# A change to a kernel

A Trainium2 kernel in raw Bass. Each change is traced through the code before it is run; then its result is given, and at the end why.

## The inputs

From the reference program:

~~~python
D_MODEL = 1024
BATCH = 1
SEQ = 128
DEPTH = 2
DEC_BATCH = 1
DEC_SEQ = 512
PAST_LEN = 128
GRID_W = 64
N_EVEN = (DEPTH + 1) // 2
N_ODD = DEPTH // 2
NA_HEADS = 8
NA_HEAD_DIM = 64
NA_ROWS = 8
NA_COLS = 16
MLA_HEADS = 8
MLA_Q_RANK = 384
MLA_KV_RANK = 256
MLA_NOPE_DIM = 64
MLA_ROPE_DIM = 32
MLA_V_DIM = 64
RET_HEADS = 4
RET_DK = D_MODEL // RET_HEADS
RET_DV = 2 * D_MODEL // RET_HEADS
RET_CHUNK = 128
FFN_DIM = ((8 * D_MODEL // 3 + 127) // 128) * 128
N_MOD = 9
Q_BLOCK = 128
ROPE_BASE = 10000.0
EPS = 1e-6
NA_WIDTH = NA_HEADS * NA_HEAD_DIM
MLA_OUT = MLA_HEADS * MLA_V_DIM
EVEN_IN = 3 * NA_WIDTH + MLA_Q_RANK + MLA_KV_RANK + MLA_ROPE_DIM
RET_IN = 2 * RET_HEADS * RET_DK + 3 * RET_HEADS * RET_DV
kernel_name = 'hybrid_diffusion_na_mla_retention_step'
_drawn_inputs = setup_inputs
def setup_inputs(seed: int = 0) -> dict:
    key = jax.random.key(seed)
    ks = iter(jax.random.split(key, 32))
    f32 = jnp.float32
    D = D_MODEL
    def nrm(shape, scale):
        return jax.random.normal(next(ks), shape, f32) * scale
    base_decay = jnp.log(1.0 - 2.0 ** (-5.0 - jnp.arange(RET_HEADS, dtype=f32)))
    return {
        'x_prompt': nrm((BATCH, SEQ, D), 1.0),
        'x_sample': nrm((DEC_BATCH, DEC_SEQ, D), 1.0),
        'c': nrm((DEC_BATCH, D), 1.0),
        'cache_na_k': nrm((DEC_BATCH, N_EVEN, PAST_LEN, NA_HEADS, NA_HEAD_DIM), 1.0),
        'cache_na_v': nrm((DEC_BATCH, N_EVEN, PAST_LEN, NA_HEADS, NA_HEAD_DIM), 1.0),
        'cache_mla_ckv': nrm((DEC_BATCH, N_EVEN, PAST_LEN, MLA_KV_RANK), 1.0),
        'cache_mla_krope': nrm((DEC_BATCH, N_EVEN, PAST_LEN, MLA_ROPE_DIM), 1.0),
        'state_ret': nrm((DEC_BATCH, N_ODD, 2, RET_HEADS, RET_DK, RET_DV), 0.5),
        'c_ctx': nrm((D,), 1.0),
        'norm_g': 1.0 + nrm((DEPTH, 3, D), 0.05),
        'ada_w': nrm((DEPTH, D, N_MOD * D), 0.5 * D ** -0.5),
        'ada_b': nrm((DEPTH, N_MOD * D), 0.02),
        'ffn_w13': nrm((DEPTH, 2, D, 2 * FFN_DIM), D ** -0.5),
        'ffn_w2': nrm((DEPTH, 2, FFN_DIM, D), FFN_DIM ** -0.5),
        'mix_w_in': nrm((N_EVEN, D, EVEN_IN), D ** -0.5),
        'mla_q_norm': 1.0 + nrm((N_EVEN, MLA_Q_RANK), 0.05),
        'mla_kv_norm': 1.0 + nrm((N_EVEN, MLA_KV_RANK), 0.05),
        'mla_w_uq': nrm((N_EVEN, MLA_Q_RANK, MLA_HEADS * (MLA_NOPE_DIM + MLA_ROPE_DIM)), MLA_Q_RANK ** -0.5),
        'mla_w_ukv': nrm((N_EVEN, MLA_KV_RANK, MLA_HEADS * (MLA_NOPE_DIM + MLA_V_DIM)), MLA_KV_RANK ** -0.5),
        'na_rpb': nrm((N_EVEN, NA_HEADS, 2 * NA_ROWS - 1, 2 * NA_COLS - 1), 0.05),
        'mix_w_out': nrm((N_EVEN, NA_WIDTH + MLA_OUT, D), (NA_WIDTH + MLA_OUT) ** -0.5),
        'ret_w_in': nrm((N_ODD, D, RET_IN), D ** -0.5),
        'ret_log_decay': base_decay[None, None, :] * (1.0 + nrm((N_ODD, 2, RET_HEADS), 0.1)),
        'ret_w_out': nrm((N_ODD, RET_HEADS * RET_DV, D), (RET_HEADS * RET_DV) ** -0.5),
        'final_norm_g': 1.0 + nrm((D,), 0.05),
    }
def setup_inputs(seed=0):
    import zlib
    import numpy as np
    out = dict(_drawn_inputs(seed))
    spreads = {}
    factors = {'cache_na_k': 3.336,
     'cache_mla_ckv': 6.46,
     'cache_mla_krope': 8.0,
     'mla_q_norm': 8.0,
     'na_rpb': 64.0}
    for name, (base, spread) in spreads.items():
        noise = np.random.default_rng([zlib.crc32(name.encode()), seed]).standard_normal(out[name].shape)
        drawn = base * np.exp(spread * noise) if base else spread * noise
        out[name] = __import__('jax').numpy.asarray(drawn.astype(out[name].dtype))
    for name, factor in factors.items():
        out[name] = (out[name] * factor).astype(out[name].dtype)
    return out
~~~

## The kernel

This version passes the check below. Parts that the changes do not touch are left out, as marked.

~~~python
import math
from contextlib import ExitStack
import numpy as np
import concourse.bass as bass
from concourse import mybir
D = 1024
P = 128
KD = D // P
NCTX, NLAT, PAST = 128, 512, 128
T = NCTX + NLAT
HT = T // 2
NT = T // P
# ... lines 13 to 59 left out
NA_OUT = [6, 1]
# ... lines 61 to 113 left out
    slot, after = {}, {}
# ... lines 115 to 152 left out
def ctx_of(ap):
    return ap[:, 0:NCTX]
def lat_of(ap):
    return ap[:, NCTX:T]
def by_rows(ap):
    return ap.rearrange("p (r c) -> p r c", c=GRID_W)
def by_columns(ap):
    return ap.rearrange("p (c r) -> p r c", r=ROWS)
def build(nc, a):
# ... lines 162 to 164 left out
    with ctx:
# ... lines 166 to 224 left out
        g2f = place("g2", 6 * 2 * T, f32r)
        g2 = g2f.rearrange("p (k s t) -> p k s t", k=6, s=2)
# ... lines 227 to 265 left out
        cqr = place("cqr", 3 * T, at=em_at).rearrange("p (k t) -> p k t", k=3)
        ckvr = place("ckvr", 2 * (PAST + T), at=em_at + 3 * T * 4).rearrange("p (k t) -> p k t", k=2)
# ... lines 268 to 276 left out
        cq2 = h2
        ckv2 = h2f[:, 3 * 2 * T:3 * 2 * T + 4 * (PAST + T)].rearrange("p (k s t) -> p k s t", k=2, s=2)
# ... lines 279 to 291 left out
        rq = over("rq", 2 * T, e_end).rearrange("p (k t) -> p k t", k=2)
        rk_at = el[0]
        rk = over("rk", 2 * T, e_end).rearrange("p (k t) -> p k t", k=2)
        rqd = place("rqd", 4 * 2 * P, at=rk_at).rearrange("p (a k c) -> p a k c", a=4, k=2)
        el[0] = e_at
        rsx = over("rsx", 2 * DV, crow_at)
        rst = over("rst", 2 * 2 * DV, crow_at).rearrange("p (s c) -> p s c", s=2)
        rat = over("rat", 2 * NT * P, crow_at).rearrange("p (s t c) -> p s t c", s=2, t=NT)
        ron = over("ron", 2 * DV, crow_at).rearrange("p (a c) -> p a c", a=2)
        rtab = over("rtab", 4 * P, crow_at).rearrange("p (a c) -> p a c", a=4)
        rcon = over("rcon", 6 * P, crow_at).rearrange("p (a c) -> p a c", a=6)
        rpos = over("rpos", 8, crow_at)
        rtmp = rope_tmp
        ps = ctx.enter_context(nc.psum_tensor("ps", [P, 8, 512], fp32))
        def pair(i, half=HT):
            return bank2(i)[:, 512 - half:512 + half]
        def pair_half(i, k, half=HT):
            return ps[:, 2 * i, 512 - half:512] if k == 0 else ps[:, 2 * i + 1, 0:half]
        def bank2(i):
            return ps[:, 2 * i:2 * i + 2, :].rearrange("p b c -> p (b c)")
        names = {}
        def sem(name):
            names[name] = ctx.enter_context(nc.semaphore(name))
            return names[name]
        wt_load = [sem(f"wt_load{i}") for i in range(RING)]
        wt_hi, wt_lo = sem("wt_hi"), sem("wt_lo")
        wt_free = sem("wt_free")
        cc_ld, const_ld = sem("cc_ld"), sem("const_ld")
        x_ld = [sem(f"x_ld{i}") for i in range(KD // 2)]
        sc_done = sem("sc_done")
# ... lines 322 to 328 stand in the diff
        up_free = sem("up_free")
        g_hi = sem("g_hi")
        g_lo = sem("g_lo")
        x_upd = sem("x_upd")
        sq_done, sq_add, st_mm = sem("sq_done"), sem("sq_add"), sem("st_mm")
        x_h0, dn_half = sem("x_h0"), sem("dn_half")
        n_var, n_pow, n_diag, n_rb = sem("n_var"), sem("n_pow"), sem("n_diag"), sem("n_rb")
        n_u, h_hi, h_lo = sem("n_u"), sem("h_hi"), sem("h_lo")
        h_odd, h_sum, h_val = sem("h_odd"), sem("h_sum"), sem("h_val")
        left_hi, left_lo, left_free, left_sum = sem("left_hi"), sem("left_lo"), sem("left_free"), sem("left_sum")
        p_copied, u2_done, v_done = sem("p_copied"), sem("u2_done"), sem("v_done")
        c12_done, c21_done, c22_done = sem("c12_done"), sem("c21_done"), sem("c22_done")
        silu_half, g1_done, g_half = sem("silu_half"), sem("g1_done"), sem("g_half")
        t_val, t_hi, t_lo = sem("t_val"), sem("t_hi"), sem("t_lo")
        t_neg, t_sub = sem("t_neg"), [sem(f"t_sub{v}") for v in range(3)]
        dve_step = sem("dve_step")
        pool_step = sem("pool_step")
        em_ev, em_kr, v_mm, v_ev = sem("em_ev"), sem("em_kr"), sem("v_mm"), sem("v_ev")
        em_ld, em_ld2, em_ld3, em_ld4 = sem("em_ld"), sem("em_ld2"), sem("em_ld3"), sem("em_ld4")
        esq_done, est_mm = sem("esq_done"), sem("est_mm")
        e_var, e_pow, e_diag, e_rb = sem("e_var"), sem("e_pow"), sem("e_diag"), sem("e_rb")
        c_n, c_hi, c_lo = sem("c_n"), sem("c_hi"), sem("c_lo")
        s_mm, s_neg, s_exp, s_p = sem("s_mm"), sem("s_neg"), sem("s_exp"), sem("s_p")
        t_mm, t_ev, pv_mm = sem("t_mm"), sem("t_ev"), sem("pv_mm")
        o_hi, o_lo = sem("o_hi"), sem("o_lo")
        rows_ld = [sem("rows_ld0"), sem("rows_ld1")]
        bias_rdy, pad_done = sem("bias_rdy"), sem("pad_done")
        mp_mm = sem("mp_mm")
        kb_rope, q_rope, mq_ev, mk_ev = sem("kb_rope"), sem("q_rope"), sem("mq_ev"), sem("mk_ev")
        vb_mm, vb_ev = sem("vb_mm"), sem("vb_ev")
# ... lines 359 to 477 left out
        def _(pool):
# ... lines 479 to 515 left out
            def low_part(nn, h, k):
                pool.wait_ge(h_hi, chunk(nn, h, k))
                value = h_value(h, k) if nn in NORM_BEFORE else half_of(tmp_u[:, k % 4, :], h)
                pool.tensor_tensor(half_of(h2[:, k, 1, :], h), value,
                                   half_of(h2[:, k, 0, :], h).bitcast(fp32), ALU.subtract).then_inc(h_odd, 1)
# ... lines 521 to 532 left out
                for b in range(ADA_AT[q] + ahead, ADA_AT[q] + ADA_FFN[q]):
                    condition_load(b)
            def t_lows(q):
                for v in range(3):
                    pool.wait_ge(t_neg, 3 * q + v + 1)
                    pool.dma_start(t_part(v, 1), tsum[v], accum_op=ALU.add).then_inc(t_sub[v], 16)
            for b in range(2):
                pool.dma_start(ada1[b], a["ada"][2 * b:2 * b + 2].rearrange("b p c -> p b c")).then_inc(ada1_load[b], 16)
            norm_pow(0)
            pool.wait_ge(ada_mm, 2)
            row_load(crow)
            for h in range(2):
                for k in (1, 3, 5, 7):
                    low_part(0, h, k)
            ffn_conditions(0)
            pool.wait_ge(wt_free, done(pair_block(0, LAST, ROUNDS[LAST] - 1) + 1))
            row_load(crow_em)
            for b in range(2):
                condition_load(ADA_FFN[0] + b)
            norm_pow(1)
            for b in range(2, ADA_EM):
                condition_load(ADA_FFN[0] + b)
            pool.wait_ge(e_var, 1)
            pool.tensor_tensor(nrs[:, 0:2 * NT], nvar[:, 0:2 * NT], mhalf[:, 0:2 * NT], ALU.pow).then_inc(e_pow, 1)
            pool.wait_ge(h_lo, 16)
            pool.wait_ge(h_odd, 16)
            steps = 0
            pool.wait_ge(ada_op, worked(ADA_FFN[0] + ADA_EM - 1))
            for buf in bias:
                for at, cols in ((NA_BIAS[1], 192), (NA_BIAS[2], 256), (NA_BIAS[4], 192)):
# ... lines 563 to 568 stand in the diff
                    if h >= 1:
                        pool.wait_ge(bias_rdy, h)
                    rows_load(h + 1)
                if h >= 2:
                    pool.wait_ge(s_neg, 5 * (h - 2) + 4)
                pool.wait_ge(rows_ld[h % 2], 16 * (h // 2 + 1))
                r3 = rows[:, h % 2, :].rearrange("p (n r) -> p n r", r=ROWS)
                for b, n0, n1, m0 in ((1, 8, 32, 0), (2, 0, 32, 24), (4, 0, 24, 56)):
                    n = n1 - n0
                    dst = bias[h % 2][:, NA_BIAS[b]:NA_BIAS[b] + n * ROWS].rearrange("p (n r) -> p n r", r=ROWS)
                    ins = pool.tensor_tensor(dst, r3[:, n0:n1, :],
# ... lines 580 to 585 stand in the diff
            row_load(crow)
            norm_pow(2)
            ffn_conditions(1)
            norm_pow(3)
            ffn_conditions(2)
            norm_pow(4)
            pool.wait_ge(r_ld, 48)
            for hd in range(RH):
                pool.wait_ge(r_tab, 4 * hd + 2)
                for s in range(2):
                    pool.tensor_tensor(rtab[:, s, :], rtab[:, s, :], rcon[:, 2 + s, :], ALU.mult).then_inc(r_tabm, 1)
                lat = 0
                for i, (t, s, reads, makes) in enumerate(STEPS):
                    g = NSTEP * hd + i
                    if reads:
                        def q_decay(j, tt, ss):
                            if j == 0:
                                pool.wait_ge(r_tab, 4 * hd + 4)
                                pool.wait_ge(r_rope, 4 * hd + 4)
                                pool.wait_ge(r_kt, NT * (hd + 1))
                                pool.wait_ge(r_at, NT * (hd + 1))
                            if j >= 4:
                                pool.wait_ge(r_omm, NSTEP * hd + 2 + j - 4 + 1)
                            pool.tensor_tensor(rqd[:, j % 4, :, :], rq[:, :, tt * P:(tt + 1) * P],
                                               rtab[:, 2 + ss:3 + ss, :].to_broadcast([P, 2, P]),
                                               ALU.mult).then_inc(r_qd, 1)
                        if lat == 0:
                            for j in range(2):
                                q_decay(j, STEPS[2 + j][0], STEPS[2 + j][1])
                        if lat + 2 < 8:
# ... lines 616 to 641 left out
        def _(act):
            def split(n, slot=None):
# ... lines 644 to 647 left out
                act.activation(w2[:, slot_of(n), 0, :], raw_of("w", n), ACT.Copy).then_inc(wt_hi, 1)
            def split_in(q, n):
# ... lines 650 to 652 left out
                act.activation(w2[:, slot_of(n), 0, 0:cols], raw_of("w", n)[:, 0:cols], ACT.Copy).then_inc(wt_hi, 1)
            def left_high(q, f, n, m):
                if 1 <= m <= 4:
                    act.wait_ge(left_sum, 4 * seventh(q, f) + m)
                    act.activation(left(q, f, m, 0), left_value(q, f, m), ACT.Copy).then_inc(left_hi, 1)
# ... lines 658 to 661 left out
                act.activation(left(q, f, m, 0), quarter(b, half), ACT.Copy).then_inc(left_hi if m == 0 else wt_hi, 1)
            def t_high(q, v):
                act.wait_ge(t_val, t_first(q) + 1 + v)
                if v < 3:
                    act.activation(t_part(v, 0), tsum[v], ACT.Copy)
                else:
                    act.activation(h2[:, 0:4, 0, HT:T], tscr, ACT.Copy).then_inc(t_hi, 1)
            def t_negative(q, v):
                act.activation(t_part(v, 1), tsum[v], ACT.Copy, scale=-1.0).then_inc(t_neg, 1)
# ... lines 671 to 690 left out
            def norm_tail(nn, ready, l, s, second=lambda: None, third=lambda: None):
# ... lines 692 to 697 left out
                for h in range(2):
                    for k in range(KD if l is not None else 0):
                        act.wait_ge(n_u, chunk(nn, h, k))
                        if nn in NORM_BEFORE:
# ... lines 702 to 705 left out
                            act.wait_ge(h_val, 16 * NORM_BEFORE.index(nn) + 8 * h + k + 1)
                            act.activation(half_of(h2[:, k, 0, :], h), h_value(h, k), ACT.Copy).then_inc(h_hi, 1)
# ... lines 708 to 714 left out
                        if odd:
                            ins.then_inc(h_sum, 1)
                            act.wait_ge(h_sum, 8 * (nn == 4) + 4 * h + k // 2 + 1)
                            ins = act.activation(half_of(h2[:, k, 0, :], h), half_of(tmp_u[:, k % 4, :], h), ACT.Copy)
# ... lines 719 to 725 left out
            def first_result(sg, s):
                act.wait_ge(left_free, 5 * sg + 1)
                act.activation(swu[:, s, :], ps[:, 4 * s, 0:HT], ACT.Copy).then_inc(p_copied, 1)
            def second_result(sg, s):
# ... lines 730 to 732 left out
                act.activation(swu[:, 2, :], ps[:, 4 * s + 2, 0:HT], ACT.Copy).then_inc(p_copied, 1)
            def first_pairs(q, r, u):
# ... lines 735 to 760 left out
                act.activation(g2[:, u, 0, :], tmp_g[:, u % 2, :], ACT.Copy).then_inc(g_hi, 1)
# ... lines 762 to 776 left out
            def seven_products(q, r, u):
# ... lines 778 to 781 left out
                def first_half_high(f, u):
                    act.wait_ge(up_free, FT * q + f + 3)
                    act.activation(g2[:, u, 0, 0:HT], tmp_g[:, u % 2, 0:HT], ACT.Copy).then_inc(g_half, 1)
# ... lines 785 to 815 left out
                act.activation(g2[:, u, 0, HT:T], tmp_g[:, s, HT:T], ACT.Copy).then_inc(g_half, 1)
# ... lines 817 to 861 left out
            for j in range(2):
                act.wait_ge(ada_op, 16 * (j + 1))
                act.activation(acc[0:2, j, :], bank2(j)[0:2, :], ACT.Copy).then_inc(ada_rowc, 1)
# ... lines 865 to 877 left out
            act.dma_start(ckvr[:, :, 0:PAST], a["cache_ckv"]).then_inc(em_ld2, 16)
            for e in range(13):
# ... lines 880 to 883 left out
                if 5 <= e < 9:
                    act.activation(qz[2 * (e - 5)][0:64], src[0:64], ACT.Copy, scale=NAD ** -0.5)
                    act.activation(qz[2 * (e - 5) + 1][64:128], src[64:128], ACT.Copy, scale=NAD ** -0.5
                                   ).then_inc(em_ev, 1)
                else:
                    dst = cqr[:, e, :] if e < 3 else ckvr[:, e - 3, PAST:] if e < 5 else ka[:, e - 9, PAST:]
                    act.activation(dst, src, ACT.Copy).then_inc(em_ev, 1)
                j = e - 5
                if 0 <= j < 5:
# ... lines 893 to 895 left out
                    src = cqr[:, j, :] if j < 3 else ckvr[:, j - 3, PAST:]
                    act.activation(esq[:, j % 2, :], src, ACT.Square).then_inc(esq_done, 1)
            act.wait_ge(em_ev, 13)
            for e in range(4):
                act.dma_start(a["new_k"][:, e], ctx_of(ka[:, e, PAST:])).then_inc(out_done, 16)
# ... lines 901 to 908 left out
            for j in range(2):
                act.dma_start(a["new_ckv"][:, j], ctx_of(ckvr[:, j, PAST:])).then_inc(em_ld4, 16)
            def latent_hi(j):
                if j < 3:
                    act.activation(ctx_of(cq2[:, j, 0, :]), ctx_of(cqr[:, j, :]), ACT.Copy)
                    act.activation(by_rows(lat_of(cq2[:, j, 0, :])), by_columns(lat_of(cqr[:, j, :])), ACT.Copy
                                   ).then_inc(c_hi, 1)
                else:
                    act.activation(ckv2[:, j - 3, 0, :], ckvr[:, j - 3, :], ACT.Copy).then_inc(c_hi, 1)
            def exp_unit(g, na):
                h, b = UNITS[g % NU]
                act.wait_ge(s_neg, g + 1)
                nk = keys_of(b, na)
                if na and b:
                    act.activation(sbs[g % 3][:, 0:nk], sbs[g % 3][:, 0:nk], ACT.Exp, bias=negmax[:, g % 3:g % 3 + 1],
                                   scale=-1.0, accum_out=rsum[:, g % 3:g % 3 + 1]).then_inc(s_exp, 1)
                else:
                    if g >= 3:
                        act.wait_ge(t_mm, g - 2)
                    act.activation(sbs[g % 3][:, 0:nk], score_bank(g)[:, 0:nk], ACT.Exp,
                                   bias=negmax[:, g % 3:g % 3 + 1],
                                   scale=1.0 if na else (NOPE + ROPE) ** -0.5,
                                   accum_out=rsum[:, g % 3:g % 3 + 1]).then_inc(s_exp, 1)
            def pt_evac(g):
                h, b = UNITS[g % NU]
                act.wait_ge(t_mm, g + 1)
                if g >= 5:
                    act.wait_ge(pv_mm, g - 4)
                if b == 0:
                    act.activation(pt_ctx, turned(g)[:, 0:P], ACT.Copy).then_inc(t_ev, 1)
                else:
# ... lines 940 to 950 stand in the diff
                if p == 0:
                    act.wait_ge(wt_free, done(n0 + 21))
                act.activation(lat_of(g2[:, p, 0, :]), ps[:, 6, :], ACT.Copy)
                act.activation(ctx_of(g2[:, p, 0, :]), ps[:, 7, 0:P], ACT.Copy).then_inc(o_hi, 1)
            exp_unit(0, True)
            act.wait_ge(em_kr, 1)
            for t in range(len(V_AT)):
                if t < len(V_AT) - 1:
                    act.wait_ge(v_mm, t + 1)
                else:
                    act.wait_ge(wt_free, done(n0 + 17))
                if t == 2:
                    act.activation(va_na[6][64:128], ps[64:128, V_BANK[t], :], ACT.Copy)
                if t == 4:
                    act.activation(va_na[7][0:64], ps[0:64, V_BANK[t], :], ACT.Copy)
                act.activation(va_ctx if t == 0 else va_na[V_OF[t]], ps[:, V_BANK[t], :], ACT.Copy
                               ).then_inc(v_ev, 1)
            act.wait_ge(v_ev, 1)
            act.dma_start(a["new_v"], va_ctx).then_inc(out_done, 16)
            for g in range(NU):
                if g:
# ... lines 972 to 985 stand in the diff
            act.wait_ge(out_done, 16 * 6)
            act.wait_ge(c_lo, 5)
            for h in range(MLH):
                act.dma_start(kb[h][64:96, 0:PAST], a["cache_kr"]).then_inc(em_ld4, 16)
            split(n0 + 22 + LEAD, (n0 + 22 + LEAD) % RING)
            for t in range(6):
                if t < 5:
                    act.wait_ge(vb_mm, t + 1)
                else:
                    act.wait_ge(wt_free, done(n0 + 22))
                act.activation(va[:, t, :], ps[:, 2 + t, :], ACT.Copy).then_inc(vb_ev, 1)
            for p in range(4):
                n = n0 + 23 + p
                split(n + LEAD, (n + LEAD) % RING)
                for hh in range(2):
                    act.wait_ge(mp_mm, 2 * p + hh + 1)
                    act.activation(qb[0:NOPE, 2 * p + hh, :], pair((3 * p + hh) % 4)[0:NOPE], ACT.Copy
                                   ).then_inc(mq_ev, 1)
                act.wait_ge(wt_free, done(n))
                for hh in range(2):
                    act.activation(kb[2 * p + hh][0:NOPE, :],
                                   pair((3 * p + 2) % 4, (PAST + T) // 2)[NOPE * hh:NOPE * hh + NOPE], ACT.Copy
                                   ).then_inc(mk_ev, 1)
            for g in range(NU, 2 * NU):
                exp_unit(g, False)
                if g > NU:
                    pt_evac(g - 1)
                    if g % 10 == 1 and g > NU + 1:
                        o_part((g - NU) // 10 - 1, 4)
# ... lines 1015 to 1058 left out
            for hd in range(RH):
# ... lines 1060 to 1063 left out
                for t in range(NT):
                    act.activation(rv[:, t, :], ps[:, H.v_banks[t], :], ACT.Copy).then_inc(r_ev, 1)
                act.wait_ge(r_tab, 4 * hd + 4)
                for s in range(2):
                    for u in range(4):
                        lead((H.gb if s else H.gf) + u)
                        for t in RET_KT[u] if s == 0 else ():
                            act.wait_ge(r_kt, NT * hd + t + 1)
                            for d in range(2):
                                ins = act.activation(rkt[:, d, t, :], ps[:, 5 + t % 3, 0:DK], ACT.Copy,
# ... lines 1074 to 1092 left out
                act.activation(g2[:, 0:4, 0, 0:NCTX], ps[:, 0, :].rearrange("p (j t) -> p j t", j=4), ACT.Copy)
                for j in range(4):
                    act.wait_ge(r_yt, 4 * hd + j + 1)
                    act.activation(lat_of(g2[:, j, 0, :]), ps[:, 4 + j, :], ACT.Copy).then_inc(o_hi, 1)
# ... lines 1097 to 1109 left out
        def _(dve):
            steps = [0]
            def link(ins):
                steps[0] += 1
                ins.then_inc(dve_step, 1)
                dve.wait_ge(dve_step, steps[0])
            def split(n):
                if n < NBLOCKS:
                    dve.wait_ge(wt_hi, n + 1)
                    slot, cols = slot_of(n), block_cols(n)
                    dve.tensor_tensor(w2[:, slot, 1, 0:cols], raw_of("w", n)[:, 0:cols],
                                      w2[:, slot, 0, 0:cols].bitcast(fp32), ALU.subtract).then_inc(wt_lo, 1)
# ... lines 1122 to 1136 left out
            def ada_out(j):
                dve.wait_ge(ada_op, worked(KD * (j - 1) - 1))
                dst, b = mod[:, j, :, :], adab[:, j, :].rearrange("p (m o) -> p m o", o=1)
                link(dve.tensor_tensor(dst, acol[:, :, 0:2], b.to_broadcast([P, KD, 2]), ALU.add))
# ... lines 1141 to 1162 left out
            def norm_scale(l, s):
                dve.wait_ge(ada_ev, NMOD * l + 3 * s + 2 if l or s else 1)
                link(dve.tensor_scalar(amul, mod[:, NMOD * l + 3 * s + 1], 1.0, None, ALU.add))
                link(dve.tensor_tensor(amul, amul, gcol[:, 3 * l + s, :].rearrange("p (m o) -> p m o", o=1)
                                       .to_broadcast([P, KD, 2]), ALU.mult))
            def half_lines(nn, h, l, s, after):
                xn = x_cols if nn < 2 else x
                dve.wait_ge(n_rb, 2 * nn + h + 1)
                for k in range(KD + 2):
                    if k < KD:
                        if k >= 4 and nn in NORM_BEFORE:
                            dve.wait_ge(h_val, 16 * NORM_BEFORE.index(nn) + 8 * h + k - 3)
                        elif k >= 4:
                            low_done(dve, nn, h, k - 4)
                        for c0, c1, st in half_parts(h):
                            ins = dve.scalar_tensor_tensor(tmp_u[:, k % 4, c0:c1], xn[:, k, c0:c1], amul[:, k, st:st + 1],
                                                           pair(2)[:, c0:c1], ALU.mult, ALU.mult)
                        ins.then_inc(n_u, 1)
                    if k >= 2 and k % 2 == 0:
                        dve.wait_ge(h_hi, chunk(nn, h, k - 2))
                        if nn in NORM_BEFORE:
                            ins = dve.tensor_tensor(half_of(h2[:, k - 2, 1, :], h), h_value(h, k - 2),
                                                    half_of(h2[:, k - 2, 0, :], h).bitcast(fp32), ALU.subtract)
                        for c0, c1, st in half_parts(h) if nn not in NORM_BEFORE else ():
                            ins = dve.scalar_tensor_tensor(h2[:, k - 2, 1, c0:c1], tmp_u[:, (k - 2) % 4, c0:c1],
                                                           mod[:, NMOD * l + 3 * s, k - 2, st:st + 1],
                                                           h2[:, k - 2, 0, c0:c1].bitcast(fp32), ALU.add, ALU.subtract)
# ... lines 1190 to 1200 left out
            def add_half(m, h, pr, g, count):
# ... lines 1202 to 1204 left out
                for c0, c1, st in half_parts(h):
                    ins = dve.scalar_tensor_tensor(xn[:, m, c0:c1], pair(pr)[:, c0:c1], g[:, m, st:st + 1],
# ... lines 1207 to 1219 left out
            def add_to_x(m, pr, g, count):
# ... lines 1221 to 1223 left out
                for part, st in ((ctx_of, 0), (lat_of, 1)):
                    ins = dve.scalar_tensor_tensor(part(xn[:, m, :]), part(pair(pr)),
                                                   g[:, m, st:st + 1], part(xn[:, m, :]), ALU.mult, ALU.add)
                ins.then_inc(x_upd, 1)
            def add_by_rows(m, pr, g, count):
                dve.wait_ge(x_upd, count - 1)
                dve.scalar_tensor_tensor(ctx_of(x[:, m, :]), ctx_of(pair(pr)), g[:, m, 0:1], ctx_of(x_cols[:, m, :]),
                                         ALU.mult, ALU.add)
                dve.scalar_tensor_tensor(by_rows(lat_of(x[:, m, :])), by_columns(lat_of(pair(pr))), g[:, m, 1:2],
                                         by_columns(lat_of(x_cols[:, m, :])), ALU.mult, ALU.add).then_inc(x_upd, 1)
# ... lines 1234 to 1237 left out
            def left_second_sum(q, f, n):
# ... lines 1239 to 1241 left out
                dve.tensor_tensor(left_value(q, f, 2), left_value(q, f, 1), quarter(n, 0), ALU.subtract
                                  ).then_inc(left_sum, 1)
            def left_fourth_sum(q, f, n):
                wait_slot(dve, q, product(q, f, 3))
                dve.wait_ge(left_sum, 4 * seventh(q, f) + 2)
                dve.tensor_tensor(left_value(q, f, 3), quarter(n, 1), left_value(q, f, 2), ALU.subtract
                                  ).then_inc(left_sum, 1)
            def left_third_sum(q, f, n):
                wait_slot(dve, q, product(q, f, 4))
                dve.tensor_tensor(left_value(q, f, 4), quarter(n + 1, 0), quarter(n, 0), ALU.subtract
                                  ).then_inc(left_sum, 1)
            def left_low(q, f, n, m):
                sg = seventh(q, f)
                hi, lo = left(q, f, m, 0).bitcast(fp32), left(q, f, m, 1)
                if m >= 5:
                    dve.wait_ge(wt_hi, n + m - 4)
                    dve.tensor_tensor(lo, quarter(n + m - 5, 1), hi, ALU.subtract).then_inc(wt_lo, 1)
# ... lines 1259 to 1262 left out
                dve.tensor_tensor(lo, left_value(q, f, m) if m else quarter(n, 0), hi, ALU.subtract).then_inc(left_lo, 1)
            def t_values(q):
# ... lines 1265 to 1269 left out
                dve.tensor_tensor(tsum[0], t1, t3, ALU.subtract).then_inc(t_val, 1)
# ... lines 1271 to 1273 left out
                dve.tensor_tensor(tsum[1], t2, tsum[0], ALU.subtract).then_inc(t_val, 1)
                dve.wait_ge(t_val, t_first(q) + 2)
                dve.tensor_tensor(tsum[2], t3, tsum[1], ALU.subtract).then_inc(t_val, 1)
                for k in range(4, KD):
                    low_done(dve, nn, 0, k)
                dve.tensor_tensor(tscr, tscr, tsum[1], ALU.subtract).then_inc(t_val, 1)
            def t_low(q):
                dve.wait_ge(t_hi, q + 1)
                dve.tensor_tensor(h2[:, 0:4, 1, HT:T], tscr, h2[:, 0:4, 0, HT:T].bitcast(fp32), ALU.subtract
                                  ).then_inc(t_lo, 1)
            def first_pairs(q, r, u):
# ... lines 1285 to 1311 left out
                dve.tensor_tensor(g2[:, u, 1, :], tmp_g[:, u % 2, :], g2[:, u, 0, :].bitcast(fp32), ALU.subtract
# ... lines 1313 to 1333 left out
            def seven_products(q, r, u):
# ... lines 1335 to 1359 left out
                def first_half_low(f, u):
                    dve.wait_ge(g_half, 2 * seventh(q, f) + 2)
                    dve.tensor_tensor(g2[:, u, 1, 0:HT], tmp_g[:, u % 2, 0:HT], g2[:, u, 0, 0:HT].bitcast(fp32),
                                      ALU.subtract).then_inc(g_lo, 1)
# ... lines 1364 to 1410 left out
                dve.tensor_tensor(g2[:, u, 1, HT:T], tmp_g[:, s, HT:T], g2[:, u, 0, HT:T].bitcast(fp32), ALU.subtract)
# ... lines 1412 to 1415 left out
            def ffn(q, l, s):
                nn, n0, xb = NORM_AFTER[q], down_block(q, LAST, 0), FFN_X[q] + 8 * LAST
                for r, nf in enumerate(ROUNDS):
# ... lines 1419 to 1423 left out
                    if r == 0:
                        ada_blocks(ADA_GATE[q])
                        dve.wait_ge(ada_ev, NMOD * l + 3 * s + 3)
                        link(dve.tensor_scalar(gate, mod[:, NMOD * l + 3 * s + 2], 0.5, None, ALU.mult))
# ... lines 1428 to 1540 left out
                    split(n0 + e + LEAD)
                    ada_blocks(2 if e <= KD else 1 if e < 10 else 0, crow_em)
                if e <= NAH:
                    h = e - 1
                    dve.memset(qz[h][64:128] if h % 2 == 0 else qz[h][0:64], 0.0)
            dve.wait_ge(ada_op, worked(ADA_FFN[0] + ADA_EM - 1))
            dve.memset(va_na[6][0:64], 0.0)
            dve.memset(va_na[7][64:128], 0.0).then_inc(pad_done, 1)
            dve.wait_ge(est_mm, 5)
            dve.tensor_scalar(nvar[:, 0:NT], ps[:, 6, 0:NT], 1.0 / QR, EPS, ALU.mult, ALU.add)
            dve.tensor_scalar(nvar[:, NT:2 * NT], ps[:, 6, 8:8 + NT], 1.0 / KVR, EPS, ALU.mult, ALU.add
                              ).then_inc(e_var, 1)
            rstd_diag(NT, 1, e_var, e_pow, e_diag, 0)
            split(n0 + 12 + LEAD)
            dve.wait_ge(e_rb, 1)
            for j in range(3):
                dve.scalar_tensor_tensor(cqr[:, j, :], cqr[:, j, :], gq[:, j:j + 1], pair(3),
                                         ALU.mult, ALU.mult).then_inc(c_n, 1)
            rstd_diag(NT, 1, e_var, e_pow, e_diag, NT)
            split(n0 + 13 + LEAD)
            dve.wait_ge(wt_free, done(n0 + 13))
            dve.wait_ge(e_rb, 2)
            for j in range(2):
                dve.scalar_tensor_tensor(ckvr[:, j, PAST:], ckvr[:, j, PAST:], gq[:, 3 + j:4 + j],
                                         pair(3), ALU.mult, ALU.mult).then_inc(c_n, 1)
            pk = pair(EM_PAIR[13])
            dve.tensor_tensor(rope_tmp[0:32], lat_of(pk[96:128]), rope_mla[96:128], ALU.mult)
            link(dve.tensor_tensor(rope_mla[0:32], lat_of(pk[64:96]), rope_mla[64:96], ALU.mult))
            link(dve.tensor_tensor(rope_mla[0:32, :], rope_mla[0:32, :], rope_tmp[0:32, :], ALU.add))
            dve.tensor_copy(rope_mla[32:64, 0:P], ctx_of(pk[64:96])).then_inc(em_kr, 1)
# ... lines 1571 to 1586 stand in the diff
                nm = negmax[:, g % 3:g % 3 + 1]
                src = score_bank(g)
                if na and b:
                    dve.wait_ge(bias_rdy, h + 1)
                    if g >= 3:
                        dve.wait_ge(t_mm, g - 2)
                    nk, at = keys_of(b, na), NA_BIAS[b]
                    dve.tensor_tensor_reduce(sbs[g % 3][:, 0:nk], src[:, 0:nk], bias[h % 2][:, at:at + nk], -1.0, -NEG,
                                             ALU.add, ALU.min, nm).then_inc(s_neg, 1)
                elif na:
                    dve.tensor_reduce(nm, src[:, 0:P], AX.X, ALU.max, negate=True).then_inc(s_neg, 1)
                else:
                    nk = keys_of(b, na)
                    link(dve.tensor_reduce(nm, src[:, 0:nk], AX.X, ALU.max, negate=True))
                    dve.tensor_scalar(nm, nm, (NOPE + ROPE) ** -0.5, None, ALU.mult).then_inc(s_neg, 1)
            def normalise(g):
                h, b = UNITS[g % NU]
                nk = keys_of(b, g < NU)
                dve.wait_ge(s_exp, g + 1)
                c = g % 3
# ... lines 1607 to 1620 stand in the diff
                                  lat_of(g2[:, p, 0, :]).bitcast(fp32), ALU.subtract)
                dve.tensor_tensor(ctx_of(g2[:, p, 1, :]), ps[:, 7, 0:P],
                                  ctx_of(g2[:, p, 0, :]).bitcast(fp32), ALU.subtract).then_inc(o_lo, 1)
            scores(0, True)
            for g in range(NU):
# ... lines 1626 to 1638 stand in the diff
                dve.wait_ge(wt_free, done(n0 + 18 + j))
                for m in (2 * j, 2 * j + 1):
                    add_by_rows(m, (m + 1) % 4, mod[:, 5], EM_X + m + 1)
            split(n0 + 22 + LEAD)
            dve.wait_ge(em_ld4, 32)
            dve.wait_ge(out_done, 16 * 6)
            for h in range(MLH):
                dve.tensor_copy(lat_of(kb[h][64:96, PAST:]), rope_mla[0:32])
                dve.tensor_copy(ctx_of(kb[h][64:96, PAST:]), rope_mla[32:64, 0:P]).then_inc(kb_rope, 1)
            dve.wait_ge(rope_ld, 16)
            for p in range(4):
                split(n0 + 23 + p + LEAD)
                for hh in range(2):
                    h = 2 * p + hh
                    dve.wait_ge(mp_mm, h + 1)
                    pq = pair((3 * p + hh) % 4)
                    if h:
                        dve.wait_ge(q_rope, h)
                    dve.tensor_tensor(rope_tmp[64:96], lat_of(pq[96:128]), rope_mla[96:128], ALU.mult)
                    link(dve.tensor_tensor(lat_of(qb[64:96, h, :]), lat_of(pq[64:96]), rope_mla[64:96], ALU.mult))
                    dve.tensor_copy(ctx_of(qb[64:96, h, :]), ctx_of(pq[64:96]))
                    dve.tensor_tensor(lat_of(qb[64:96, h, :]), lat_of(qb[64:96, h, :]), rope_tmp[64:96], ALU.add
                                      ).then_inc(q_rope, 1)
            scores(NU, False)
            for g in range(NU, 2 * NU):
                if g + 1 < 2 * NU:
                    scores(g + 1, False)
                normalise(g)
                if g % 10 == 1 and g > NU + 1:
                    o_part((g - NU) // 10 - 1, 4)
# ... lines 1669 to 1674 left out
            link(dve.tensor_scalar(lgn, lgd, -1.0, None, ALU.mult))
            dve.tensor_tensor(lgn, lgn, lgd, ALU.min).then_inc(r_lg, 1)
            def rotate(dst, e, scaled, count, pr):
# ... lines 1678 to 1685 left out
                src = lat_of(pair(pr)).rearrange("p (r c) -> p r c", c=GRID_W)
                out = lat_of(dst).rearrange("p (r c) -> p r c", c=GRID_W)
# ... lines 1688 to 1690 left out
                dve.tensor_scalar(ctx_of(dst), ctx_of(pair(pr)), DK ** -0.5 if scaled else 1.0, None,
                                  ALU.mult)
                link(dve.tensor_tensor(out, src, cs[0], ALU.mult))
                dve.tensor_tensor(lat_of(dst), lat_of(dst), rtmp, ALU.add
# ... lines 1695 to 1706 left out
            for hd in range(RH):
# ... lines 1708 to 1711 left out
                for u in range(4):
                    split(H.gf + u + LEAD)
                    for t in RET_AT_TILES[u]:
                        dve.wait_ge(r_at, NT * hd + t + 1)
                        for s in range(2):
                            ins = dve.tensor_tensor(rat[:, s, t, :], ps[:, 5 + (NT + t) % 3, 0:P], rtab[:, s, :],
# ... lines 1718 to 1729 left out
                for i, (t, s, reads, makes) in enumerate(STEPS):
# ... lines 1731 to 1734 left out
                    link(dve.bn_stats(bnst[:, g % 2, 0:6], ps[:, 2 + i % 2, :]))
                    link(dve.bn_aggr(bnmv[:, g % 2, :], bnst[:, g % 2, 0:6]))
# ... lines 1737 to 1763 left out
                for j in range(4):
                    dve.wait_ge(o_hi, 8 + 4 * hd + j + 1)
                    if j == 0:
                        dve.tensor_tensor(g2[:, 0:4, 1, 0:NCTX], ps[:, 0, :].rearrange("p (j t) -> p j t", j=4),
                                          g2[:, 0:4, 0, 0:NCTX].bitcast(fp32), ALU.subtract)
                    dve.tensor_tensor(lat_of(g2[:, j, 1, :]), ps[:, 4 + j, :],
                                      lat_of(g2[:, j, 0, :]).bitcast(fp32), ALU.subtract).then_inc(o_lo, 1)
# ... lines 1771 to 1783 left out
        def _(pe):
# ... lines 1785 to 1815 left out
            def of_g(k, ri):
                return g2[:, k, ri, :]
# ... lines 1818 to 1892 left out
            def down_part(q, r, m, pr, k0, k1, h0=0, h1=2):
                nf, n = ROUNDS[r], down_block(q, r, m)
                base = m % PER[r] * nf * P
                for k in range(k0, k1):
# ... lines 1897 to 1899 left out
                    for wi, ri in ((0, 0), (0, 1), (1, 0)):
                        for half in range(h0, h1):
                            mm = pe.matmul(pair_half(pr, half), w2[:, slot_of(n), wi, c:c + P],
                                           half_of(g2[:, k, ri, :], half), start=k + wi + ri == 0,
# ... lines 1904 to 2026 left out
            def score_mm(g, na):
# ... lines 2028 to 2037 left out
                if b == 0:
                    mm = pe.matmul(sc_out[:, 0:P], lhs, ctx_of(k[:, PAST:]), start=True, stop=True)
                else:
                    w0, nw = NA_WINDOW[b] if na else (0, NLAT)
                    pe.matmul(sc_out[:, 0:nw], lhs, lat_of(k[:, PAST:])[:, w0:w0 + nw], start=True, stop=True)
# ... lines 2043 to 2056 left out
            def value_mm(g, na):
                h, b = UNITS[g % NU]
                pe.wait_ge(t_ev, g + 1)
                if b == 1 and g >= 10 and (na or h % 2 == 0):
                    pe.wait_ge(oe_lo if na and h % 2 == 0 else o_lo, g // 10)
                r0 = 64 * (h % 2)
                if b and na:
                    for kt, (_, tile) in enumerate(NA_CHUNKS[b]):
                        mm = pe.matmul(ps[:, NA_OUT[h % 2], (b - 1) * P:b * P],
# ... lines 2066 to 2075 left out
                mm.then_inc(pv_mm, 1)
# ... lines 2077 to 2114 left out
            def out_proj(n, xb, lag, lo, pairs=None, before_last_pair=None):
                for j in range(4):
                    have(n + j)
                    for v in range(2):
# ... lines 2119 to 2124 left out
                        mm = ch_tile(n + j, pr, of_g, kts=4, base=v * 4 * P, free=False, start_wait=(
                            lambda k: pe.wait_ge(o_lo, lo + k + 1)) if m == 0 else None)
                    mm.then_inc(wt_free, 1)
            def last_out_proj(n, xb, lo, nn):
                for m in range(MH[nn]):
# ... lines 2130 to 2133 left out
                    mm = ch_tile(n + j, (m + 1) % 3, of_g, kts=4, base=v * 4 * P, free=False, start_wait=(
                        lambda k: pe.wait_ge(o_lo, lo + k + 1)) if m == 0 else None)
# ... lines 2136 to 2159 left out
            tok_tiles(n0 + 22, 1, lambda k, ri: ckv2[:, k, ri, :], 2, range(6), lambda t: 2 + t,
                      lambda t: pe.wait_ge(x_upd, EM_X + 5 + t // 2), ckv_tile, None, vb_mm)
            pe.wait_ge(c_lo, 5)
            for p in range(4):
                n = n0 + 23 + p
                have(n)
                for c in range(3 * p, 3 * p + 3):
# ... lines 2167 to 2177 left out
                    if c % 3 < 2:
                        ch_tile(n, c % 4, lambda k, ri: cq2[:, k, ri, :], kts=3, base=c % 3 * 3 * P, free=False
                                ).then_inc(mp_mm, 1)
                    else:
                        ch_tile(n, c % 4, lambda k, ri: ckv2[:, k, ri, :], kts=2, base=6 * P, width=(PAST + T) // 2)
# ... lines 2183 to 2195 left out
            for hd in range(RH):
# ... lines 2197 to 2231 left out
                def gb_wait(t):
                    if t < 3:
                        pe.wait_ge(r_atev, NT * (hd + 1))
                    else:
                        pe.wait_ge(r_ev, 15 * hd + 5 + H.banks.index((5 + t) % 8) + 1)
# ... lines 2237 to 2368 left out
def shape_constants():
# ... lines 2370 to 2384 left out
    for at, p in ((0, np.arange(ROWS)), (8, np.arange(GRID_W))):
        g = angles(p, DK // 4)
        cols = slice(at, at + len(p))
# ... lines 2388 to 2466 left out
~~~

## The check

Each version is built for the chip and then run in the instruction-level simulator with its race detector on. The run must end, and the outputs must be finite and agree with the reference within bounds. A version can fail by a data race, a semaphore race, a deadlock, NaN or inf, wrong values, a read of memory that it has not written, or a refusal by the build. The simulator fills memory that was never written with NaN and refuses most reads of bytes that still belong to an earlier tile. The race detector takes semaphore waits and drains, with what follows from them, as order. Queue order serves between TensorE's matmuls and transposes, except in the row-tile case below; on another engine it does not order a compute instruction's write after an earlier compute instruction's read, whatever the distance. It also counts as data races, when nothing orders them, two engines on one PSUM bank and 32-partition quadrant, reads included; two matmuls from different row tiles of one tiling mode into one bank and quadrant; and two Pool instructions in which different Q7 cores both read or both write the same 16 partitions, the cores being counted from each operand's start partition. A wait on an engine's compute instruction covers its earlier compute instructions. Most reads of SBUF or PSUM bytes last written under another tensor's name are refused, padding included.

## Change 1, to the kernel above

~~~diff
--- before.py
+++ after.py
@@ -322,7 +322,7 @@
         ada_op, ada_mm, ada_ev = sem("ada_op"), sem("ada_mm"), sem("ada_ev")
         ada1_load = [sem(f"ada1_load{i}") for i in range(ADA1 // 2)]
         cond_ld = [sem(f"cond_ld{i}") for i in range(2)]
-        oe_hi, oe_lo = sem("oe_hi"), sem("oe_lo")
+        oe_hi, oe_lo, oc_hi = sem("oe_hi"), sem("oe_lo"), sem("oc_hi")
         rope_ld = sem("rope_ld")
         ada_rowc, crow_ld, crow_done = sem("ada_rowc"), sem("crow_ld"), sem("crow_done")
         silu_done = sem("silu_done")
@@ -563,6 +563,16 @@
                     pool.memset(buf[:, at + cols:at + cols + PAST], 0.0)
             def rows_load(h):
                 pool.dma_start(rows[:, h % 2, :], a["rpb"][h]).then_inc(rows_ld[h % 2], 16)
+            def latent_lo(j):
+                pool.wait_ge(c_hi, j + 1)
+                if j < 3:
+                    pool.tensor_tensor(ctx_of(cq2[:, j, 1, :]), ctx_of(cqr[:, j, :]),
+                                       ctx_of(cq2[:, j, 0, :]).bitcast(fp32), ALU.subtract)
+                    pool.tensor_tensor(by_rows(lat_of(cq2[:, j, 1, :])), by_columns(lat_of(cqr[:, j, :])),
+                                       by_rows(lat_of(cq2[:, j, 0, :])).bitcast(fp32), ALU.subtract).then_inc(c_lo, 1)
+                else:
+                    pool.tensor_tensor(ckv2[:, j - 3, 1, :], ckvr[:, j - 3, :], ckv2[:, j - 3, 0, :].bitcast(fp32),
+                                       ALU.subtract).then_inc(c_lo, 1)
             rows_load(0)
             for h in range(NAH):
                 if h + 1 < NAH:
@@ -580,6 +590,9 @@
                                              colmask[:, m0:m0 + n].rearrange("p (n o) -> p n o", o=1)
                                              .to_broadcast([P, n, ROWS]), ALU.add)
                 ins.then_inc(bias_rdy, 1)
+                if h:
+                    for j in {1: (0,), 2: (1, 2), 3: (3, 4)}.get(h, ()):
+                        latent_lo(j)
             pool.wait_ge(em_kr, 1)
             pool.dma_start(rope_mla[64:128], a["rope_rows"]).then_inc(rope_ld, 16)
             pool.wait_ge(s_mm, 2 * NU)
@@ -940,11 +953,14 @@
                     n = 3 if g < NU else 5
                     act.activation(pt[:, 0:n, (b - 1) * P:b * P],
                                    turned(g)[:, 0:n * P].rearrange("p (k q) -> p k q", k=n), ACT.Copy).then_inc(t_ev, 1)
-            def o_head(p, v):
+            def o_head_ctx(p, v):
                 act.wait_ge(pv_mm, 10 * p + 5 * v + 5)
                 r = slice(64 * v, 64 * v + 64)
-                act.activation(lat_of(g2[r, p, 0, :]), ps[r, NA_OUT[v], :], ACT.Copy)
-                act.activation(ctx_of(g2[r, p, 0, :]), ps[r, 7, v * P:v * P + P], ACT.Copy
+                act.activation(ctx_of(g2[r, p, 0, :]), ps[r, 7, v * P:v * P + P], ACT.Copy).then_inc(oc_hi, 1)
+            def o_head_lat(p, v):
+                act.wait_ge(pv_mm, 10 * p + 5 * v + 5)
+                r = slice(64 * v, 64 * v + 64)
+                act.activation(lat_of(g2[r, p, 0, :]), ps[r, NA_OUT[v], :], ACT.Copy
                                ).then_inc(o_hi if v else oe_hi, 1)
             def o_part(p, base):
                 act.wait_ge(pv_mm, 10 * (base + p) + 10)
@@ -972,14 +988,19 @@
                     exp_unit(g, True)
                 if g >= 1:
                     pt_evac(g - 1)
-                    if g <= 5:
-                        latent_hi(g - 1)
-                    if g % 10 == 8:
-                        o_head(g // 10, 0)
-                    if g % 10 == 1 and g > 1:
-                        o_head(g // 10 - 1, 1)
+                    if g in (4, 5, 9, 10, 14):
+                        latent_hi((4, 5, 9, 10, 14).index(g))
+                    if g % 10 == 7:
+                        o_head_ctx(g // 10, 0)
+                    if g % 10 == 2 and g > 2:
+                        o_head_ctx(g // 10 - 1, 1)
+                    if g % 10 == 9:
+                        o_head_lat(g // 10, 0)
+                    if g % 10 == 4 and g > 4:
+                        o_head_lat(g // 10 - 1, 1)
             pt_evac(NU - 1)
-            o_head(3, 1)
+            o_head_ctx(3, 1)
+            o_head_lat(3, 1)
             for m in range(4):
                 split(n0 + 18 + m + LEAD, (n0 + 18 + m + LEAD) % RING)
             act.wait_ge(em_ld4, 32)
@@ -1571,16 +1592,6 @@
             split(n0 + 14 + LEAD)
             for j in range(15, 18):
                 split(n0 + j + LEAD)
-            def latent_lo(j):
-                dve.wait_ge(c_hi, j + 1)
-                if j < 3:
-                    dve.tensor_tensor(ctx_of(cq2[:, j, 1, :]), ctx_of(cqr[:, j, :]),
-                                      ctx_of(cq2[:, j, 0, :]).bitcast(fp32), ALU.subtract)
-                    dve.tensor_tensor(by_rows(lat_of(cq2[:, j, 1, :])), by_columns(lat_of(cqr[:, j, :])),
-                                      by_rows(lat_of(cq2[:, j, 0, :])).bitcast(fp32), ALU.subtract).then_inc(c_lo, 1)
-                else:
-                    dve.tensor_tensor(ckv2[:, j - 3, 1, :], ckvr[:, j - 3, :], ckv2[:, j - 3, 0, :].bitcast(fp32),
-                                      ALU.subtract).then_inc(c_lo, 1)
             def scores(g, na):
                 h, b = UNITS[g % NU]
                 dve.wait_ge(s_mm, g + 1)
@@ -1607,14 +1618,17 @@
                 link(dve.reciprocal(rinv[:, c:c + 1], rsum[:, c:c + 1]))
                 dve.tensor_scalar(sbs[c][:, 0:nk], sbs[c][:, 0:nk], rinv[:, c:c + 1], None, ALU.mult
                                   ).then_inc(s_p, 1)
-            def o_head(p, v):
-                dve.wait_ge(o_hi if v else oe_hi, p + 1)
+            def o_head_ctx(p, v):
+                dve.wait_ge(oc_hi, 2 * p + v + 1)
                 dve.wait_ge(s_mm, 10 * p + 10)
                 r = slice(64 * v, 64 * v + 64)
+                link(dve.tensor_tensor(ctx_of(g2[r, p, 1, :]), ps[r, 7, v * P:v * P + P],
+                                       ctx_of(g2[r, p, 0, :]).bitcast(fp32), ALU.subtract))
+            def o_head_lat(p, v):
+                dve.wait_ge(o_hi if v else oe_hi, p + 1)
+                r = slice(64 * v, 64 * v + 64)
                 dve.tensor_tensor(lat_of(g2[r, p, 1, :]), ps[r, NA_OUT[v], :],
-                                  lat_of(g2[r, p, 0, :]).bitcast(fp32), ALU.subtract)
-                dve.tensor_tensor(ctx_of(g2[r, p, 1, :]), ps[r, 7, v * P:v * P + P],
-                                  ctx_of(g2[r, p, 0, :]).bitcast(fp32), ALU.subtract).then_inc(o_lo if v else oe_lo, 1)
+                                  lat_of(g2[r, p, 0, :]).bitcast(fp32), ALU.subtract).then_inc(o_lo if v else oe_lo, 1)
             def o_part(p, base):
                 dve.wait_ge(o_hi, base + p + 1)
                 dve.tensor_tensor(lat_of(g2[:, p, 1, :]), ps[:, 6, :],
@@ -1626,13 +1640,17 @@
                 if g + 1 < NU:
                     scores(g + 1, True)
                 normalise(g)
-                if 2 <= g < 7:
-                    latent_lo(g - 2)
                 if g % 10 == 8:
-                    o_head(g // 10, 0)
-                if g % 10 == 1 and g > 1:
-                    o_head(g // 10 - 1, 1)
-            o_head(3, 1)
+                    o_head_ctx(g // 10, 0)
+                if g % 10 == 3 and g > 3:
+                    o_head_ctx(g // 10 - 1, 1)
+                if g % 10 == 0 and g:
+                    o_head_lat(g // 10 - 1, 0)
+                if g % 10 == 5 and g > 5:
+                    o_head_lat(g // 10 - 1, 1)
+            o_head_lat(3, 0)
+            o_head_ctx(3, 1)
+            o_head_lat(3, 1)
             dve.wait_ge(ada_ev, 6)
             for j in range(4):
                 split(n0 + 18 + j + LEAD)
~~~

### Trace

**Step 1. Hunks in order.**
- Semaphores: `oc_hi` is added.
- Pool: `latent_lo(j)` is added (waits `c_hi`, reads `cqr`/`ckvr`, writes the `[.., 1, ..]` half of `cq2`/`ckv2`, increments `c_lo`). It is called after `bias_rdy` at h=1 (j=0), h=2 (j=1,2) and h=3 (j=3,4).
- Act: `o_head` is split into `o_head_ctx` (bank 7, `oc_hi`) and `o_head_lat` (bank `NA_OUT[v]` = 6 or 1, `oe_hi`/`o_hi`).
- Act loop: `latent_hi` moves to g = 4, 5, 9, 10, 14. Ctx runs at g%10 = 7 and 2, lat at 9 and 4, with the last two after the loop.
- DVE: `latent_lo` and its calls are removed.
- DVE: `o_head` is split the same way. Ctx is linked and keeps `s_mm`; lat has no `s_mm` wait.
- DVE loop: ctx at g%10 = 8 and 3, lat at 0 and 5, then lat(3,0), ctx(3,1), lat(3,1).

**Step 2. Counts of `oc_hi`, `oe_hi`, `o_hi`.** NA has 8 heads of 5 units, so NU = 40. Act ctx runs at g = 7, 12, 17, 22, 27, 32, 37 and the end, which gives `oc_hi` 1 to 8 in the order (0,0), (0,1), (1,0), and so on. DVE asks for `2 * p + v + 1` at 8, 13, 18, 23, 28, 33, 38 and the end: 1 to 8. Act lat v=0 runs at 9, 19, 29, 39, and DVE takes it at 10, 20, 30 and after the loop. Act lat v=1 runs at 14, 24, 34 and the end, and DVE takes it at 15, 25, 35 and the end. The guards `g > 2`, `g > 4`, `g > 3`, `g > 5` drop the false first trips. Each head occurs exactly once, and each semaphore has one incrementing engine.

**Step 3. Can bank 7 be overwritten before both readers finish?** The next writer of the same columns is the ctx value matmul of head h+2. Whether b=0 is first or last in a head is in a left-out line, so the earlier case is taken: unit 10p+10 for v=0. `value_mm` waits `t_ev` 10p+11. That increment is Act's `pt_evac(10p+10)`, after Act's ctx read at trip 10p+7. `pt_evac` waits `t_mm`, and the turned scores come from DVE's `normalise(10p+10)`, later than the DVE ctx read at trip 10p+8, which `link` has waited out. For v=1 the reads are at 10p+12 and 10p+13 and the earliest writer of the same columns is unit 10p+15: the same chain. The next head's ctx matmul writes the other 128 columns of the same quadrants: with b=0 last in a head that is unit 10p+9 after v=0's reads and unit 10p+14 after v=1's, the same chain. On this bank Act and DVE are ordered by `oc_hi` for one head and use different quadrants across v. Closed.

**Step 4. Banks 6 and 1, now held longer.** PE has `pe.wait_ge(oe_lo if na and h % 2 == 0 else o_lo, g // 10)` at b=1. If b=1 opens a head, unit 10 needs `oe_lo` 1, given by DVE at trip 10 after `scores(11)` and `normalise(10)`. Could that be a cycle? `value_mm(10)` already needs `t_ev` 11, hence DVE's `normalise(10)`, which follows `scores(11)` and its `s_mm` 12. So `score_mm(11)` must precede that value matmul already. DVE then needs only `oe_hi` 1 from Act trip 9. Unit 15 needs `o_lo` 1: DVE trip 15, fed by Act trip 14. The last case, unit 35, needs `o_lo` 3: DVE trip 35, Act trip 34. If b=1 is second in a head, the slack is one unit larger. No cycle.

**Step 5. Act's waits on `pv_mm`.** Trip 10p+7 waits for 10p+5, a distance of three units from the current one; trip 10p+12 waits for 10p+10, also three. The old calls waited at 10p+8 for 10p+5 and at 10p+11 for 10p+10, so the closest old distance was two. The new waits demand no faster PE progress than that. The final ones follow `pt_evac(39)` and match the old.

**Step 6. The `s_mm` wait missing from DVE's lat.** It may guard g2's low half against score operands placed there; the placement is left out. DVE lat(p,v) always follows ctx(p,v) in DVE's program, and ctx waited for `s_mm` 10p+10. For p=0, v=0 that is trip 8 before trip 10. The last lat(3,0) also follows it: `scores(39)` waited for 40. Act's high half still waits for `pv_mm`, as it did before. The order remains.

**Step 7. Does `o_lo` still cover all parts for the output projection?** The projection waits `o_lo, lo + k + 1`. DVE's lat(p,1) is the last of four writes of pair p. For p=3 the tail order is lat(3,0), ctx(3,1), lat(3,1), with ctx(3,0) at trip 38. A wait on the last covers the earlier ones, and DVE has itself waited for each high half. Covered.

**Step 8. Pool as the new reader and writer.** Operands are SBUF, start at partition 0, and have equal shapes: 8 by 64 for `by_rows`/`by_columns`, 640 - 128 = 512 elements. `low_part` shows the same f32r output with a `bitcast(fp32)` operand on Pool. No PSUM operand appears, so the Trainium skill's page "PSUM — Partial Sum Buffer" rule that GpSimd cannot touch PSUM is kept. All operands map core k to the same 16 partitions, so no cores cross. Sources: `c_n` is DVE's in-place scaling; Act reads `cqr` before `c_hi`, and Act's wait for `c_n` is in left-out lines. Act's read needs that order in both versions, and Pool inherits it. The h2 space read by the V tiles is free: Act waited `done(n0 + 17)` before every `latent_hi`, and Pool waits for `c_hi`.

**Step 9. Could Pool deadlock with the scores?** After h=1, Pool waits for `c_hi` 1 (Act trip 4), which needs scores of head 0 only. After h=2, `c_hi` 3 comes at Act trip 9, needing `bias_rdy` 2, already given. Then bias h=3 gives 4, needed first at unit 15. After h=3, `c_hi` 5 comes at Act trip 14, needing `bias_rdy` 3. Bias h=4 gives 5, wanted at unit 20. In each trip `ins.then_inc(bias_rdy, 1)` precedes `latent_lo`. The chain advances.

**Step 10. Waits lost with DVE's block.** DVE no longer waits for `c_hi`. Its later `kb` writes might reuse `cqr`/`ckvr` space (placement left out). Is DVE ordered after the Act and Pool reads? Pool's `latent_lo(4)` precedes its bias instructions for h = 4 to 7, and DVE waits `bias_rdy, h + 1` up to 8. That covers Pool's reads and, through Pool's wait for `c_hi` 5, Act's. Act and PE still wait `c_lo` 5, now incremented by Pool alone. This closes one place where the engine change could have left a write unordered.

**Step 11. Weighing.** No fault is established. The riskiest new access is Pool's late read of `cqr`/`ckvr`, closed by `dve.wait_ge(bias_rdy, h + 1)` and by the `c_lo` waits. Next is DVE's bank 7 read, closed by `link` before the later `normalise`. Left-out placements and the PE loop leave some doubt, mainly of a data race. The forecast is that the version passes.

Verdict before the run: it passes the check (chance of passing: 84 in 100).

### Result

The version passed the check. It also gave the right result on a Trainium2 chip.

## Why change 1 passed

A near version failed with a data race:

~~~text
RaceCondition: Single-core race (core 0)
READ(g2_89) without proper synchronization with prior op WRITE(g2_89) which is Activation instruction #557, but this READ is only synchronized with Activation instructions through #556.
Prior Instruction I-3757 : ACT Activation wait:S[pv_mm]>=40 out=[dt.float32r@g2_89_set+495360:[[7680, 64], [1, 128]]] in=[dt.float32@ps_set+265856:[[4096, 64], [1, 128]], 0, 1, 0] func=ActivationFunctionType.Copy  update:S[oc_hi]++1
[cut]
~~~

From that version to this one:

~~~diff
--- before.py
+++ after.py
@@ -1000,6 +1000,6 @@
                         o_head_lat(g // 10 - 1, 1)
             pt_evac(NU - 1)
+            o_head_ctx(3, 1)
             o_head_lat(3, 1)
-            o_head_ctx(3, 1)
             for m in range(4):
                 split(n0 + 18 + m + LEAD, (n0 + 18 + m + LEAD) % RING)
@@ -1650,6 +1650,6 @@
                     o_head_lat(g // 10 - 1, 1)
             o_head_lat(3, 0)
+            o_head_ctx(3, 1)
             o_head_lat(3, 1)
-            o_head_ctx(3, 1)
             dve.wait_ge(ada_ev, 6)
             for j in range(4):
~~~

The easiest place to break is the tail, where pair p=3's output is finished in split pieces. The out projection's only printed gate on those g2 columns is `pe.wait_ge(o_lo, lo + k + 1)`, and on DVE, before that projection, only `o_head_lat(p, 1)` raises `o_lo` (`o_part` raises it later). So `o_head_lat(3, 1)` must be the last piece.

This version keeps `o_head_ctx(3, 1)` in front of it on DVE. That call waits `oc_hi` 8, the count of Act's last context write. The checker's stated rule decides: a wait on an engine's compute instruction covers its earlier compute instructions, not its later ones. A wait for `o_lo` 4 therefore brings in DVE's context write and, through `oc_hi`, Act's.

The near version ran the context call last on both engines. Its message names an Act write of 64 partitions by 128 columns, `wait:S[pv_mm]>=40`, `S[oc_hi]++1`: instruction #557, while the reader was ordered only through #556. #556 is likely Act's `o_head_lat(3, 1)`, reached through `o_hi` and `o_lo`. The reader is cut off in the message; likely it is a projection matmul. DVE's own context read waits for `oc_hi`. DVE's low context write stood outside `o_lo` there too, though the message does not name it.

The trace in hindsight. The forecast was right. Step 7 decided it: `o_head_lat(p, 1)` is the last of each pair's four DVE writes, and DVE has waited for each high half, so `o_lo` covers all. Recounted: `oc_hi` runs 1 to 8; unit 35 needs `o_lo` 3, given at DVE trip 35; `c_hi` 3 and 5 come at Act trips 9 and 14.

Steps 3, 6, 8 and 10 leaned on left-out lines: unit order within a head, the placement of g2 and of the `kb` tiles, and Act's wait for `c_n`. The simulator pass settles for this program that no race or deadlock was found there. The chip's right result is a separate observation. Step 11 ranked Pool's late reads and bank 7 above the tail, which was where the near version failed.

To carry over. When one piece of work guarded by a single completion semaphore is split into parts, check that on the signalling engine the part carrying the increment is issued last, after waits for every other engine's part, at the loop's tail as well as inside it.
